# A change to a kernel

A Trainium2 kernel in raw Bass. Each change is traced through the code before it is run; then its result is given, and at the end why.

## The inputs

From the reference program:

~~~python
D_MODEL = 1024
BATCH = 1
SEQ = 1024
DEPTH = 2
DEC_BATCH = 8
DEC_SEQ = 1
PAST_LEN = 4096
PAGE_SIZE = 128
N_A_LAYERS = DEPTH // 2
N_B_LAYERS = DEPTH - N_A_LAYERS
HEAD_DIM = 64
A_GROUPS = ((128, 1), (512, 4), (2048, 16))
N_GROUPS = len(A_GROUPS)
A_HEADS = D_MODEL // (2 * HEAD_DIM)
B_HEADS = D_MODEL // HEAD_DIM
B_KV_HEADS = 2
B_WINDOW = 128
D_FF = 2816
CONV_W = 3
ROPE_THETA = 10000.0
EPS = 1e-6
BLOCK = 128
kernel_name = "yoco_dilated_swa_sink_convffn_step"
_drawn_inputs = setup_inputs
def setup_inputs(seed: int = 0) -> dict:
    key = jax.random.key(seed)
    ks = iter(jax.random.split(key, 40))
    def nrm(shape, scale):
        return scale * jax.random.normal(next(ks), shape, jnp.float32)
    def gain(shape):
        return 1.0 + 0.05 * jax.random.normal(next(ks), shape, jnp.float32)
    def a_cache(window):
        return nrm((N_A_LAYERS, DEC_BATCH, 2, min(window, PAST_LEN), A_HEADS, HEAD_DIM), 1.0)
    tap_bias = (jnp.arange(CONV_W) == CONV_W - 1).astype(jnp.float32)[None, :, None]
    return {
        "x_prompt": nrm((BATCH, SEQ, D_MODEL), 1.0),
        "x_sample": nrm((DEC_BATCH, DEC_SEQ, D_MODEL), 1.0),
        "cache_a_kv_w128": a_cache(A_GROUPS[0][0]),
        "cache_a_kv_w512": a_cache(A_GROUPS[1][0]),
        "cache_a_kv_w2048": a_cache(A_GROUPS[2][0]),
        "cache_b_kv": nrm((DEC_BATCH, 2, min(B_WINDOW, PAST_LEN), B_KV_HEADS, HEAD_DIM), 1.0),
        "state_ffn_conv": nrm((DEPTH, DEC_BATCH, CONV_W - 1, 2 * D_FF), 1.0),
        "attn_norm_g": gain((DEPTH, D_MODEL)),
        "ffn_norm_g": gain((DEPTH, D_MODEL)),
        "a_w_in": nrm((N_A_LAYERS, D_MODEL, 3 * N_GROUPS * A_HEADS * HEAD_DIM), D_MODEL ** -0.5),
        "a_q_norm_g": gain((N_A_LAYERS, N_GROUPS, HEAD_DIM)),
        "a_k_norm_g": gain((N_A_LAYERS, N_GROUPS, HEAD_DIM)),
        "a_w_out": nrm((N_A_LAYERS, A_HEADS * HEAD_DIM, D_MODEL), (A_HEADS * HEAD_DIM) ** -0.5),
        "b_kv_norm_g": gain((D_MODEL,)),
        "b_w_kv": nrm((D_MODEL, 2 * B_KV_HEADS * HEAD_DIM), D_MODEL ** -0.5),
        "b_k_norm_g": gain((HEAD_DIM,)),
        "b_w_q": nrm((N_B_LAYERS, D_MODEL, B_HEADS * HEAD_DIM), D_MODEL ** -0.5),
        "b_q_norm_g": gain((N_B_LAYERS, HEAD_DIM)),
        "b_sinks": nrm((N_B_LAYERS, B_HEADS), 1.0),
        "b_w_out": nrm((N_B_LAYERS, B_HEADS * HEAD_DIM, D_MODEL), (B_HEADS * HEAD_DIM) ** -0.5),
        "ffn_w_up": nrm((DEPTH, D_MODEL, 2 * D_FF), D_MODEL ** -0.5),
        "ffn_conv_w": nrm((DEPTH, CONV_W, 2 * D_FF), 0.3) + tap_bias,
        "ffn_conv_b": nrm((DEPTH, 2 * D_FF), 0.02),
        "ffn_w_down": nrm((DEPTH, D_FF, D_MODEL), D_FF ** -0.5),
    }
def setup_inputs(seed=0):
    import zlib
    import numpy as np
    out = dict(_drawn_inputs(seed))
    spreads = {}
    factors = {'a_q_norm_g': 7.068, 'b_q_norm_g': 8.0, 'b_sinks': 7.785}
    for name, (base, spread) in spreads.items():
        noise = np.random.default_rng([zlib.crc32(name.encode()), seed]).standard_normal(out[name].shape)
        drawn = base * np.exp(spread * noise) if base else spread * noise
        out[name] = __import__('jax').numpy.asarray(drawn.astype(out[name].dtype))
    for name, factor in factors.items():
        out[name] = (out[name] * factor).astype(out[name].dtype)
    return out
~~~

## The kernel

This version passes the check below. Parts that the changes do not touch are left out, as marked.

~~~python
from contextlib import ExitStack
import numpy as np
import concourse.bass as bass
from concourse import mybir
F32 = mybir.dt.float32
F32R = mybir.dt.float32r
BF16 = mybir.dt.bfloat16
ALU = mybir.AluOpType
ACT = mybir.ActivationFunctionType
AX_X = mybir.AxisListType.X
P = 128
D = 1024
KC = D // P
SEQ = 1024
NS = 8
T = SEQ + NS
NT = 3
TH = T // NT
# ... lines 19 to 23 left out
NG = len(GROUPS)
A_PAIRS = 4
B_CHUNKS = 8
EPS = 1e-6
SCALE = HD ** -0.5
# ... lines 29 to 31 left out
A_CHUNKS = 36
NTILE = SEQ // P
U_QKV = RING
U_AOUT = U_QKV + A_CHUNKS
U_FFN0 = U_AOUT + 8
FFN_TURNS = FC // 2
FFN_UNITS = 6 * FFN_TURNS
U_KV = U_FFN0 + FFN_UNITS
U_BQ = U_KV + 2
U_BOUT = U_BQ + B_CHUNKS
U_FFN1 = U_BOUT + 8
U_END = U_FFN1 + FFN_UNITS
# ... lines 44 to 49 left out
def shape_constants():
# ... lines 51 to 61 left out
    spread = [i % 16 * 8 + i // 16, i // 32 * 32 + i % 16 * 2 + i % 32 // 16]
    valid = []
    for q in (x[:, None] for x in spread):
# ... lines 65 to 67 left out
    for n, v in enumerate(valid):
# ... lines 69 to 82 left out
def build(nc, a, outs):
    with ExitStack() as ctx:
        def sb(name, shape, dt=F32):
            return ctx.enter_context(nc.sbuf_tensor(name, shape, dt))
        def sem(name):
            return ctx.enter_context(nc.semaphore(name))
        hT = sb("hT", [P, KC, T])
        xh = sb("xh", [P, KC, T], F32R)
        xl = sb("xl", [P, KC, T], F32R)
# ... lines 92 to 102 left out
        rinv = sb("rinv", [P, T])
        norm_g = sb("norm_g", [P, 5, KC])
        head_g = sb("head_g", [P, 46])
        eps = sb("eps", [P, 1])
# ... lines 107 to 113 left out
        acc = ctx.enter_context(nc.psum_tensor("acc", [P, 6, 512], F32))
        aux = ctx.enter_context(nc.psum_tensor("aux", [P, 2, 512], F32))
        ident = cst[:, C_ID:C_ID + P]
        ones = cst[:, C_ONES:C_ONES + P]
# ... lines 118 to 142 left out
        lo_ready = sem("lo_ready")
        w_used = sem("w_used")
        n_sq = sem("n_sq")
        n_mm = sem("n_mm")
        n_stat = sem("n_stat")
        n_add = sem("n_add")
        n_x = sem("n_x")
        n_hi = sem("n_hi")
        n_lo = sem("n_lo")
        n_lo_odd = sem("n_lo_odd")
        third_full = sem("third_full")
        acc_evac = sem("acc_evac")
        sq_split = sem("sq_split")
        qg_split = sem("qg_split")
        aux_split = sem("aux_split")
        ssq_ready = sem("ssq_ready")
        rot_ready = sem("rot_ready")
        ln_done = sem("ln_done")
        r_ready = sem("r_ready")
        rot_used = sem("rot_used")
        qk_step = sem("qk_step")
        chunk_out = sem("chunk_out")
        stored = [sem(f"stored{i}") for i in range(2)]
        res_full = sem("res_full")
        h_added = sem("h_added")
        first_full = sem("first_full")
# ... lines 169 to 174 stand in the diff
        fhi_ready = sem("fhi_ready")
        flo_ready = sem("flo_ready")
        tail_turned = sem("tail_turned")
        tail_set = sem("tail_set")
        tail_out = sem("tail_out")
        y_turned = sem("y_turned")
        y_set = sem("y_set")
        y_out = [sem(f"y_out{i}") for i in range(2)]
        copied = sem("copied")
        chain = sem("chain")
        class Dilated:
            def __init__(self):
                self.k_in = [sem(f"a_k_in{i}") for i in range(3)]
                self.q_in = [sem(f"a_q_in{i}") for i in range(2)]
                self.v_in = [sem(f"a_v_in{i}") for i in range(2)]
# ... lines 190 to 236 left out
        class Sample:
            def __init__(self, p, slots):
# ... lines 239 to 252 left out
                self.spread = sem(f"{p}_spread")
# ... lines 254 to 256 left out
        ZA, ZB = Sample("sa", 4), Sample("sb", 2)
# ... lines 258 to 267 left out
        def split_hi(act, u0, m=0, i=0):
            slot, u, use = unit_at(u0, m, i)
            act.wait_ge(w_landed[slot], 16 * use)
            act.wait_ge(w_used, u - RING + 1)
            act.copy(w_hi[:, slot, :], w_raw[:, slot, :]).then_inc(hi_ready, 1)
        def split_ahead(act, u0, m=0, i=0):
            if m or u0 + 2 < U_END:
                split_hi(act, u0 + 2, m, i)
        def split_lo(pool, u0, m=0, i=0):
            slot, u, _ = unit_at(u0, m, i)
            pool.wait_ge(hi_ready, u + 1)
            pool.tensor_tensor(w_lo[:, slot, :], w_raw[:, slot, :], w_hi[:, slot, :].bitcast(F32),
                               ALU.subtract).then_inc(lo_ready, 1)
        def units_pool(pool, u0, u1):
            loops = (u1 - u0) // RING
            if loops:
                with pool.Fori(0, loops) as i:
                    for e in range(RING):
                        split_lo(pool, u0 + e, RING, i)
            for u in range(u0 + RING * loops, u1):
                split_lo(pool, u)
        def product(pe, out, whi, wlo, ahi, alo, first, last):
            pe.matmul(out, whi, ahi, start=first, stop=False)
            pe.matmul(out, whi, alo, start=False, stop=False)
            return pe.matmul(out, wlo, ahi, start=False, stop=last)
# ... lines 293 to 305 stand in the diff
            return acc[:, 3 * (n % 2):3 * (n % 2) + 3, 0:TH]
        def wcols(w, c, width=P):
            return w.rearrange("(k p) (c n) -> p k c n", p=P, n=width)[:, :, c, :]
        w_in = a["a_w_in"].rearrange("l k n -> (l k) n")
        w_aout = a["a_w_out"].rearrange("l k n -> (l k) n")
        w_q = a["b_w_q"].rearrange("l k n -> (l k) n")
        w_bout = a["b_w_out"].rearrange("l k n -> (l k) n")
        XS = 4
        x_stage = carve(*[1024] * XS)
        y_stage = x_stage[0:2]
        conv_stage = carve(7 * T, 512, 512, 1024, 1024)[1:]
        cw_stage, st_stage = conv_stage[0:2], conv_stage[2:4]
        xp = a["x_prompt"].rearrange("b s d -> (b s) d")
        xsm = a["x_sample"].rearrange("b s d -> (b s) d")
        def rows_in_sp(sp):
# ... lines 321 to 332 left out
        def gains_sp(sp):
            gains = [a["attn_norm_g"][0], a["ffn_norm_g"][0], a["b_kv_norm_g"], a["attn_norm_g"][1],
                     a["ffn_norm_g"][1]]
            for n, g in enumerate(gains):
# ... lines 337 to 401 left out
        def rows_in_dve(v):
            v.memset(head_rows, 1.0).then_inc(gain_rows_set, 1)
            for n in range(NTILE + 1):
                v.wait_ge(x_turned, n + 1)
                rows = P if n < NTILE else NS
                for b in range(2):
                    v.tensor_copy(hT[:, 4 * b:4 * b + 4, P * n:P * n + rows],
# ... lines 409 to 412 left out
            v.tensor_copy(norm_g[:].rearrange("p n k -> p (n k)"), aux[:, 1, 64:64 + 5 * KC]).then_inc(gains_set, 1)
# ... lines 414 to 422 left out
        def consts_dve(v):
            v.memset(eps[:], EPS).then_inc(const_set, 1)
# ... lines 425 to 433 left out
            v.tensor_scalar(neg_sink[:], neg_sink[:], -1.0, None, ALU.mult).then_inc(const_set, 1)
            v.wait_ge(gains_set, 2)
            v.tensor_scalar(sink_col[:], sink_col[:], 1.0 / SCALE, None, ALU.mult).then_inc(const_set, 1)
# ... lines 437 to 439 left out
        def wait_normed(eng, n, k):
            eng.wait_ge((n_lo, n_lo_odd)[k % 2], KC // 2 * n + k // 2 + 1)
        def norm_lo(eng, n, k):
            eng.wait_ge(n_hi, 8 * n + k + 1)
            eng.tensor_tensor(xl[:, k, :], xf_n[k % XF], xh[:, k, :].bitcast(F32), ALU.subtract) \
                .then_inc((n_lo, n_lo_odd)[k % 2], 1)
        def norm_pool(pool, n):
            for k in range(1, KC, 2):
                norm_lo(pool, n, k)
        sq_n0, sq_n1, sq_sum = carve(7000, T, T, T)[1:]
        sq_n = [sq_n0, sq_n1]
        STAT = {0: 0, 1: 1, 2: 2, 4: 3}
        def square_act(act, n, k, ready):
            ready(act)
            if k > 1:
                act.wait_ge(n_add, 7 * STAT[n] + k - 2)
            act.activation(sq_sum if k == 0 else sq_n[k % 2], hT[:, k, :], ACT.Square).then_inc(n_sq, 1)
        def square_dve(v, n, k):
            v.wait_ge(n_sq, 8 * STAT[n] + k + 1)
            if k:
                v.wait_ge(n_add, 7 * STAT[n] + k - 1)
                v.tensor_tensor(sq_sum, sq_sum, sq_n[k % 2], ALU.add).then_inc(n_add, 1)
# ... lines 462 to 477 stand in the diff
                v.wait_ge(n_stat, 2 * STAT[n] + 2)
            for k in range(KC):
                if k >= XF:
                    wait_normed(v, n, k - XF)
                v.scalar_tensor_tensor(xf_n[k % XF], hT[:, k, :], norm_g[:, n, k:k + 1], rinv[:],
                                       ALU.mult, ALU.mult).then_inc(n_x, 1)
                if k % 2:
                    norm_lo(v, n, k - 1)
        CONV_AT = 27
        FIRST_SPLIT = 29
        CH = 2
        CH_B = CH + A_CHUNKS
        Q_B = 24
        qg, sq_p, rr, ob0, ob1, t1b, t2b, lnb = carve(T, T, T, T, T, 2 * TH, 2 * TH, 2 * TH)
        outb = [ob0, ob1]
        sq_hi, qg_hi, sq_lo, qg_lo = f_hi[:, 0, :], f_hi[:, 1, :], f_lo[:, 0, :], f_lo[:, 1, :]
        def third(x, t):
            return x[:, TH * t:TH * t + TH]
        def counts_pe(pe):
            pe.sem_inc(w_used, RING)
# ... lines 498 to 501 left out
        def proj_normed(pe, c, u0, n):
            pe.wait_ge(lo_ready, u0 + 1)
            pe.wait_ge(acc_evac, 3 * c - 3)
            for t, mm in enumerate(normed_product(pe, u0 % RING, n)):
                mm.then_inc(w_used if t == NT - 1 else third_full, 1)
        def proj_main(pe, c, k, u0, m, i, t):
# ... lines 508 to 513 left out
            for j in range(KC):
                mm = product(pe, acc_set(k)[:, t, :], w1[:, j, :], w2[:, j, :], third(xh[:, j, :], t),
                             third(xl[:, j, :], t), j == 0, j == KC - 1)
            mm.then_inc(w_used if t == NT - 1 else third_full, 1)
        def proj_aux(pe, c, q, t):
            for bank, m, hi, lo, n, used, ready in (
# ... lines 520 to 523 left out
                pe.matmul(aux[:, bank, 0:TH], m, third(hi, t), start=True, stop=False)
                pe.matmul(aux[:, bank, 0:TH], m, third(lo, t), start=False, stop=True) \
                    .then_inc(ready, 1)
        def proj_evac(act, c, k, u0, m, i, t, gain):
# ... lines 528 to 530 left out
            else:
                act.wait_ge(w_used, u + 1)
            act.wait_ge(chunk_out, 3 * c + t - 2)
            if gain is not None:
                act.activation(third(sq_p, t), acc_set(k)[:, t, :], ACT.Square)
                act.activation(third(qg, t), acc_set(k)[:, t, :], ACT.Copy, scale=gain).then_inc(acc_evac, 1)
                act.wait_ge(acc_evac, 3 * c + t + 1)
                act.copy(third(sq_hi, t), third(sq_p, t)).then_inc(sq_split, 1)
            else:
                act.copy(third(qg, t), acc_set(k)[:, t, :]).then_inc(acc_evac, 1)
        def proj_stat(act, q, t):
# ... lines 542 to 544 left out
            act.activation(s, aux[:, 0, 0:TH], ACT.Ln, bias=eps[:], scale=1.0 / HD).then_inc(ln_done, 1)
            act.wait_ge(ln_done, 3 * q + t + 1)
            act.activation(third(rr, t), s, ACT.Exp, scale=-0.5).then_inc(r_ready, 1)
        def proj_split(v, c, q, t):
# ... lines 549 to 552 left out
            v.tensor_tensor(third(qg_lo, t), third(qg, t), third(qg_hi, t).bitcast(F32), ALU.subtract) \
                .then_inc(aux_split, 1)
            v.wait_ge(sq_split, n + 1)
            v.tensor_tensor(third(sq_lo, t), third(sq_p, t), third(sq_hi, t).bitcast(F32), ALU.subtract) \
                .then_inc(aux_split, 1)
        def proj_dve(v, c, k, q, t):
# ... lines 559 to 567 left out
            v.tensor_tensor(s1, third(qg, t), third(rope[:, 0, :], t), ALU.mult).then_inc(qk_step, 1)
            v.wait_ge(rot_ready, 3 * q + t + 1)
            v.tensor_tensor(s2, aux[:, 1, 0:TH], third(rope[:, 1, :], t), ALU.mult).then_inc(rot_used, 1)
# ... lines 571 to 575 left out
            v.tensor_tensor(third(outb[k], t), s1, third(rr, t), ALU.mult).then_inc(chunk_out, 1)
# ... lines 577 to 644 left out
        def proj_b_pe(pe):
            norm_pe(pe, 2)
            proj_normed(pe, CH_B, U_KV, 2)
            for t in range(NT):
                proj_main(pe, CH_B + 1, 1, U_KV + 1, 0, 0, t)
# ... lines 650 to 657 left out
        def proj_b_act(act):
            split_ahead(act, U_KV)
            for t in range(NT):
                proj_evac(act, CH_B, 0, U_KV, 0, 0, t, head_g[:, 36:37])
            split_ahead(act, U_KV + 1)
            for t in range(NT):
                proj_stat(act, Q_B, t)
                proj_evac(act, CH_B + 1, 1, U_KV + 1, 0, 0, t, None)
            act.wait_ge(w_used, U_BQ)
# ... lines 667 to 675 left out
        def proj_b_dve(v):
# ... lines 677 to 683 left out
            norm_dve(v, 3)
# ... lines 685 to 692 left out
        def proj_b_sp(sp):
            for n in range(2 + B_CHUNKS):
                if n + 3 < 2 + B_CHUNKS:
                    load(sp, wcols(w_q, n + 1), U_KV + n + 3)
                else:
                    load(sp, wcols(w_bout, n + 3 - 2 - B_CHUNKS), U_KV + n + 3)
                store_chunk(sp, CH_B + n, n % 2, scratch[A_CHUNKS + n])
        ADDED = {"a": 0, 0: KC, "b": KC + KC * FFN_TURNS, 1: 2 * KC + KC * FFN_TURNS}
        def out_main(pe, n, banks, u0, half, kcs, parts, done):
# ... lines 702 to 705 left out
            for t in parts:
                for j in range(kcs):
                    mm = product(pe, banks[:, t - parts[0], :], w1[:, j, P * half:P * half + P],
                                 w2[:, j, P * half:P * half + P], third(xh[:, j, :], t), third(xl[:, j, :], t),
                                 j == 0, j == kcs - 1)
            mm.then_inc(done, 1)
        def add_to_h(v, n, k):
            v.tensor_tensor(thirds(hT[:, n, :]), thirds(hT[:, n, :]), acc_set(k), ALU.add).then_inc(h_added, 1)
        PIECES = 2 * KC
        def aout_first_pe(pe, n):
# ... lines 716 to 719 left out
            out_main(pe, n // 2, acc[:, 4 + n % 2:5 + n % 2, 0:TH], U_AOUT + n // 4, n // 2 % 2, 4, (n % 2,),
                     w_used if n % 4 == 3 else first_full)
        def aout_first_dve(v, n):
            if n % 4 == 3:
                v.wait_ge(w_used, U_AOUT + n // 4 + 1)
            else:
                v.wait_ge(first_full, 3 * (n // 4) + n % 4 + 1)
            h = third(hT[:, n // 2, :], n % 2)
            v.tensor_tensor(h, h, acc[:, 4 + n % 2, 0:TH], ALU.add).then_inc(first_added, 1)
        def aout_pe(pe):
            pe.wait_ge(ZA.fin, 1)
            for n in range(KC):
                if n >= 2:
                    pe.wait_ge(h_added, n - 1)
                out_main(pe, n, acc_set(n)[:, 2:3, :], U_AOUT + 4 + n // 2, n % 2, 4, (2,),
                         w_used if n % 2 else res_full)
        def aout_act(act):
            for n in range(3, 8):
                split_ahead(act, U_AOUT + n)
                if n >= 4:
# ... lines 740 to 747 stand in the diff
                    v.wait_ge(res_full, n // 2 + 1)
                else:
                    v.wait_ge(w_used, U_AOUT + 4 + n // 2 + 1)
                h = third(hT[:, n, :], 2)
# ... lines 752 to 758 stand in the diff
            for n in range(KC):
                if n >= 2:
                    pe.wait_ge(h_added, ADDED["b"] + n - 1)
                out_main(pe, n, acc_set(n), U_BOUT + n, 0, KC, (0, 1, 2), w_used)
        def bout_act(act):
            for n in range(KC):
# ... lines 765 to 778 stand in the diff
        u_ext, c_out = [ug, uv], [cg, cv]
        UPS = 4 * FFN_TURNS
        CONV_STEPS = 4
        TURN_STEPS = 4 * CONV_STEPS
        LAST = FFN_TURNS - 1
        class Turn:
            def __init__(self, l, i, last):
                self.l, self.i, self.last = l, i, last
                self.m = 0 if last else 6
                self.off = 6 * i if last else 0
                self.ii = 0 if last else i
                self.unit0 = [U_FFN0, U_FFN1][l]
                self.up = UPS * l + 4 * i
                self.added = ADDED[l] + KC * i
                self.res = 4 + 7 * FFN_TURNS * l + 7 * i
# ... lines 794 to 804 left out
        def up_pe(pe, unit, k):
# ... lines 806 to 809 left out
            for t in range(NT):
                for j in range(KC):
                    mm = product(pe, acc_set(k)[:, t, :], w1[:, j, :], w2[:, j, :], third(xh[:, j, :], t),
                                 third(xl[:, j, :], t), j == 0, j == KC - 1)
            mm.then_inc(w_used, 1)
        def ffn_turn_pe(pe, z):
            pe.wait_ge(h_added, z.added - 1)
            up_pe(pe, z.unit(1), 1)
            pe.wait_ge(h_added, z.added)
# ... lines 819 to 828 left out
            def down(n, e, t):
                s = slots[e]
                return product(pe, acc_set(k0 + n)[:, t, :], w_hi[:, s, P * n:P * n + P],
# ... lines 832 to 837 left out
                for t in range(NT):
                    down(n, 0, t)
            pe.wait_ge(flo_ready, z.f + 2)
            for n in range(KC):
                if n >= 2:
                    pe.wait_ge(h_added, z.added + n - 1)
                elif not z.last:
                    pe.wait_ge(up_evac, z.up + n + 4)
                for t in range(NT):
                    if n >= early:
                        m0 = down(n, 0, t)
                    m1 = down(n, 1, t)
                if n < KC - 1:
                    m1.then_inc(res_full, 1)
                else:
# ... lines 853 to 859 stand in the diff
            mm.then_inc(w_used, 1)
            turns(pe, l, ffn_turn_pe)
            pe.wait_ge(conv_out, UPS * (l + 1))
            pe.wait_ge(tail_set, 2 * l)
            for s in range(5):
                mm = pe.transpose(aux[0:4 * FC, s // 4, P * (s % 4):P * (s % 4) + P],
                                  u_tail[:, 2 * s:2 * s + 2, :].rearrange("p a c -> p (a c)"), ident)
            mm.then_inc(tail_turned, 1)
        def up_evac_act(act, z, o, which, k):
            act.wait_ge(w_used, z.no(o) + 1)
            act.wait_ge(conv_out, z.up + o - 1)
            act.copy(thirds(u_ext[which][:, 2:U1]), acc_set(k)).then_inc(up_evac, 1)
        def gate_act(act, z, e):
            act.wait_ge(conv_out, z.up + 2 * e + 1)
            act.wait_ge(f_raw, z.f + e)
            act.activation(ebuf, cg, ACT.Silu).then_inc(e_ready, 1)
            act.wait_ge(f_raw, z.f + e + 1)
            act.wait_ge(w_used, z.no(1))
            act.copy(f_hi[:, e, :], fbuf).then_inc(fhi_ready, 1)
        def ffn_turn_act(act, z):
# ... lines 880 to 892 left out
            if z.last and z.l == 0:
                for k in range(KC):
                    square_act(act, 2, k, lambda e: e.wait_ge(h_added, ADDED["b"] - KC + k + 1))
            split_ahead(act, *z.unit(z.d0 + 1))
        def ffn_act(act, l):
            norm_act(act, 1 + 3 * l)
            act.preload_act_table_set("silu_and_others")
            u0 = [U_FFN0, U_FFN1][l]
            split_ahead(act, u0)
            act.wait_ge(w_used, u0 + 1)
            act.copy(thirds(u_ext[GATE][:, 2:U1]), acc_set(0)).then_inc(up_evac, 1)
            turns(act, l, ffn_turn_act)
            if l == 0:
                act.preload_act_table_set("natural_log_exp_and_others")
        def conv_dve(v, l, n, which, ch, s, products):
            u, c = u_ext[which], c_out[which]
            w = [cw[:, l, t, bass.ds(ch, 1)] for t in range(4)]
            state = [st_T[:, l, :, bass.ds(ch + 2 * FC * t, 1)] for t in range(2)]
# ... lines 911 to 916 stand in the diff
            v.scalar_tensor_tensor(c[:, 0:SEQ], u[:, 1:SEQ + 1], w[1], c[:, 0:SEQ], ALU.mult, ALU.add) \
                .then_inc(conv_step, 1)
            v.scalar_tensor_tensor(cs, state[1], w[1], cs, ALU.mult, ALU.add).then_inc(conv_step, 1)
            v.wait_ge(conv_step, s + 2)
            v.scalar_tensor_tensor(c[:, 0:SEQ], u[:, 0:SEQ], w[0], c[:, 0:SEQ], ALU.mult, ALU.add) \
                .then_inc(conv_step, 1)
            v.wait_ge(conv_step, s + 3)
            v.scalar_tensor_tensor(cs, state[0], w[0], cs, ALU.mult, ALU.add).then_inc(conv_out, 1)
        def gated_dve(v, z, e):
            v.wait_ge(conv_out, z.up + 2 * e + 2)
            v.wait_ge(e_ready, z.f + e + 1)
            v.wait_ge(flo_ready, z.f + e)
            v.tensor_tensor(fbuf, cv, ebuf, ALU.mult).then_inc(f_raw, 1)
            v.wait_ge(fhi_ready, z.f + e + 1)
            v.tensor_tensor(f_lo[:, e, :], fbuf, f_hi[:, e, :].bitcast(F32), ALU.subtract).then_inc(flo_ready, 1)
        def ffn_turn_dve(v, z):
# ... lines 933 to 936 left out
            conv_dve(v, l, z.up + 2, GATE, g + 1, s, z.f + 1)
            conv_dve(v, l, z.up + 3, VAL, FC + g + 1, s + CONV_STEPS, z.f + 1)
            gated_dve(v, z, 1)
            s += 2 * CONV_STEPS
            k0 = 0 if z.last else 1
            for n in range(KC):
                if n < KC - 1:
                    v.wait_ge(res_full, z.res + n + 1)
                else:
                    v.wait_ge(w_used, z.no(z.d0 + 1) + 1)
                add_to_h(v, n, k0 + n)
                if z.last and l == 0 and n:
                    square_dve(v, 2, n - 1)
            if not z.last:
                conv_dve(v, l, z.up + 4, GATE, g + 2, s, z.f + 2)
# ... lines 952 to 963 stand in the diff
            v.wait_ge(tail_out, 16 * TAILS * l)
            v.tensor_copy(tail_sb[0:4 * FC, 0:512], aux[0:4 * FC, 0, :]).then_inc(tail_set, 1)
            v.tensor_copy(tail_sb[0:4 * FC, 512:640], aux[0:4 * FC, 1, 0:P]).then_inc(tail_set, 1)
        TAILS = 1 + NS
        up_w = [a["ffn_w_up"][l] for l in range(2)]
        def down_unit(l, c):
            return a["ffn_w_down"][l].rearrange("(c p) (k n) -> c p k n", p=P, k=1)[c]
        CACHE_PIECES = (A_PAIRS, B_CHUNKS, 2 * FFN_TURNS + 1)
        ROW = 8 * HD
        caches = [a["cache_a_kv_w128"], a["cache_a_kv_w512"], a["cache_a_kv_w2048"]]
        out_caches = [outs["a_w128_sample"], outs["a_w512_sample"], outs["a_w2048_sample"]]
        def copy_piece(sp, g, n):
            kept, pieces = (GROUPS[g][0] - 1) * ROW, CACHE_PIECES[g]
            src = caches[g][0].rearrange("s x w h d -> (s x) (w h d)")[:, ROW:]
            dst = out_caches[g][0].rearrange("s x w h d -> (s x) (w h d)")[:, 0:kept]
# ... lines 979 to 990 left out
        def ffn_sp(sp, l):
            load(sp, wcols(up_w[l], 0), [U_FFN0, U_FFN1][l])
# ... lines 993 to 1002 left out
        STEPS_A = NG * NS // 2
# ... lines 1004 to 1009 left out
        s_qh, s_ql = [x[0:NS, 4:6, :].rearrange("p k t -> p (k t)")[:, 0:NG * CROW] for x in (xh, xl)]
        s_sel = xh[0:NS, 6, 0:NS * P].rearrange("p (s n) -> p s n", n=P)
# ... lines 1012 to 1029 left out
        a_og = [rope[:, 0, 0:SEQ], rope[:, 1, 0:SEQ], rinv[:, 0:SEQ]]
        k_stage = [w_raw[:, 1, 0:512], w_raw[:, 1, 512:1024]]
        assert U_AOUT % RING == 0
# ... lines 1033 to 1108 left out
        def rows_a(x, what):
# ... lines 1110 to 1114 left out
            return xh[:, r, 0:SEQ], xl[:, r, 0:SEQ]
# ... lines 1116 to 1154 left out
        def attn_a_loads(sp, x, what):
            if what == "q":
                if x > 1:
                    sp.wait_ge(DA.kq_lo, 2 * x)
                else:
                    sp.wait_ge(lo_ready, U_AOUT)
                sp.dma_start(raw_a(x, "q"), rows_in_scratch(0, x)).then_inc(DA.q_in[1], 16)
                return
            if x == 1:
                sp.wait_ge(lo_ready, U_AOUT + 1)
            elif x == 2:
                sp.wait_ge(w_used, U_AOUT)
# ... lines 1167 to 1170 left out
        def attn_a_sp(sp):
            outs_g = [outs["a_w128_prompt"], outs["a_w512_prompt"], outs["a_w2048_prompt"]]
            for k in range(-AHEAD, A_STEPS):
# ... lines 1174 to 1179 left out
                for x in range(1, A_GRP):
                    if k == (first_a(x - 1) + 2 if x > 1 else -3):
                        if x > 1:
                            wait_job(sp, ("v", x - 1, 1))
                        else:
                            sp.wait_ge(w_used, U_AOUT)
# ... lines 1186 to 1233 left out
        def scores_a_pe(pe, u):
# ... lines 1235 to 1242 left out
            for _, _, qc, kc, c, w in tiles_a(u):
                for n, (q, key) in enumerate(((qh, kh), (ql, kh), (qh, kl))):
# ... lines 1245 to 1324 left out
        def sample_rows_dve(v_, g):
# ... lines 1326 to 1331 left out
            v_.tensor_tensor(s_ql[:, q], bank_a(("sq", g))[0:NS, :], s_qh[:, q].bitcast(F32), ALU.subtract) \
# ... lines 1333 to 1356 left out
        def mask_a_dve(v_, u, e):
# ... lines 1358 to 1368 left out
            for _, t, _, _, c, w in tiles[per * e:per * e + per]:
                m0 = 4 * P if g == 2 else 2 * P * g + 2 * P - w
                mask = masks[:, m0:m0 + w]
                for h in range(2):
                    v_.tensor_tensor_reduce(a_s[:, u % 3, h, c:c + w], acc[:, 2 * (u % 2) + h, c:c + w], mask,
                                            scale=-SCALE, scalar=top[:], op0=ALU.add, op1=ALU.min,
# ... lines 1375 to 1417 left out
        def shares_pool(pool, i):
# ... lines 1419 to 1422 left out
            pool.tensor_tensor(a_e, n, a_min.unsqueeze(1).to_broadcast([16, NG, P]), ALU.subtract) \
                .then_inc(DA.w_step, 1)
        def shares_act(act, i):
            act.wait_ge(DA.w_step, 7 * i + 3)
            act.activation(a_e, a_e, ACT.Exp, scale=-1.0).then_inc(DA.w_exp, 1)
        def sums_pool(pool, i):
            d, s = a_st[:, :, 1, :], 7 * i + 3
            pool.wait_ge(DA.w_exp, 3 * i + 1)
            pool.tensor_tensor(d, d, a_e, ALU.mult).then_inc(DA.w_step, 1)
# ... lines 1432 to 1435 left out
        def sums_act(act, i):
            act.wait_ge(DA.w_step, 7 * i + 6)
            act.activation(a_min, a_min, ACT.Ln).then_inc(DA.w_exp, 1)
            act.wait_ge(DA.w_exp, 3 * i + 2)
            act.activation(a_min, a_min, ACT.Exp, scale=-1.0).then_inc(DA.w_exp, 1)
        def weights_pool(pool, i):
            pool.wait_ge(DA.w_exp, 3 * i + 3)
            pool.tensor_tensor(a_e, a_e, a_min.unsqueeze(1).to_broadcast([16, NG, P]), ALU.mult).then_inc(DA.w_step, 1)
        def weigh_dve(v_, i, g):
            for half in range(2):
# ... lines 1446 to 1451 left out
                v_.tensor_tensor(a_og[g][:, cols] if g else a_mix[:, cols], a_og[g][:, cols],
                                 bank_a(("w", i, g, half)), ALU.mult).then_inc(DA.out_dve, 1)
        def key_rows_dve(v_, n):
# ... lines 1455 to 1459 left out
            else:
                v_.wait_ge(lo_ready, U_AOUT + 2)
# ... lines 1462 to 1487 left out
        def split_a_act(act, x, what):
# ... lines 1489 to 1492 left out
            elif x:
                act.wait_ge(w_used, U_AOUT)
# ... lines 1495 to 1497 left out
        def split_a_lo(pool, x, what):
            hi, lo = rows_a(x, what)
            pool.wait_ge(DA.kq_hi, 2 * x + (what == "q") + 1)
            for to, of, h in zip(views_a(x, what, lo, True), views_a(x, what, raw_a(x, what), False),
                                 views_a(x, what, hi, True)):
                ins = pool.tensor_tensor(to, of, h.bitcast(F32), ALU.subtract)
            ins.then_inc(DA.kq_lo, 1)
        def exps_a_act(act, u, e):
# ... lines 1506 to 1509 left out
            for n in range(per * e, per * e + per):
                _, t, _, _, c, w = tiles[n]
                for h in range(2):
                    act.wait_ge(DA.masked, masked_to(u - 1) + 2 * n + h + 1)
                    y = a_s[:, u % 3, h, c:c + w]
                    act.activation(y, y, ACT.Exp, bias=stat_col(i, g, 0, h, t), scale=-1.0,
# ... lines 1516 to 1521 left out
        def mixed_act(act, i, half):
            cols = slice(HALF * half, HALF * half + HALF)
            act.wait_ge(DA.mixed, 4 * i + 2 + half + 1)
            act.copy(xh[:, i, cols], a_mix[:, cols]).then_inc(DA.o_hi, 1)
# ... lines 1526 to 1551 left out
        def attn_a_pool(pool):
            for k in range(-AHEAD, A_STEPS):
# ... lines 1554 to 1572 left out
                if 0 <= i < A_PAIRS and r == 9:
                    for half in range(2):
                        cols = slice(HALF * half, HALF * half + HALF)
                        pool.wait_ge(DA.o_hi, 2 * i + half + 1)
                        pool.tensor_tensor(xl[:, i, cols], a_mix[:, cols], xh[:, i, cols].bitcast(F32),
                                           ALU.subtract).then_inc(DA.o_lo, 1)
# ... lines 1579 to 1589 left out
        def attn_b_sp(sp):
            sp.wait_ge(w_used, U_BQ + B_CHUNKS)
# ... lines 1592 to 1596 left out
            def queries(c):
                sp.dma_start(xl[:, c, 0:SEQ].bitcast(F32), scratch[A_CHUNKS + 2 + c, :, 0:SEQ]) \
# ... lines 1599 to 1611 left out
        def kq_split(what, c):
            if what == "k":
                return f_hi[:, c, 0:SEQ], f_lo[:, c, 0:SEQ]
            return xh[:, c, 0:SEQ], xl[:, c, 0:SEQ]
# ... lines 1616 to 1620 left out
        def split_b_lo(v, n):
            hi, lo = kq_split(*split_order()[n])
            v.wait_ge(WB.kq_hi, n + 1)
            v.tensor_tensor(lo, lo.bitcast(F32), hi.bitcast(F32), ALU.subtract).then_inc(WB.kq_lo, 1)
# ... lines 1625 to 1630 left out
        def scores_b_pe(pe, u):
# ... lines 1632 to 1638 left out
            for e in range(2):
                t = 2 * v + e
                cols = key_cols(t)
                for n, (q, key) in enumerate(((xh, f_hi), (xl, f_hi), (xh, f_lo))):
# ... lines 1643 to 1693 left out
        def mask_b_dve(v_, u):
# ... lines 1695 to 1700 left out
            for e in range(2):
# ... lines 1702 to 1704 left out
                for h in range(2):
                    mask = masks[:, 5 * P + cols.start:5 * P + cols.stop]
                    v_.tensor_tensor_reduce(b_s[:, v, e, h, cols],
                                            acc[:, 2 * (u % 2) + h, 2 * P * e + cols.start:2 * P * e + 2 * P], mask,
                                            scale=-SCALE, scalar=neg_sink[:, 2 * c + h:2 * c + h + 1],
                                            op0=ALU.add, op1=ALU.min, accum_out=b_negm[:, v, e, h:h + 1]) \
                        .then_inc(WB.masked, 1)
        def attn_b_dve(v_):
# ... lines 1713 to 1724 left out
            for k in range(UNITS_B + 5):
# ... lines 1726 to 1734 left out
                if 0 <= k - 4 < UNITS_B and (k - 4) % 2:
                    c, b = divmod((k - 4) // 2, 2)
                    v_.wait_ge(WB.o_hi, 2 * c + b + 1)
                    v_.tensor_tensor(xl[:, c, 512 * b:512 * b + 512], aux[:, b, :],
                                     xh[:, c, 512 * b:512 * b + 512].bitcast(F32), ALU.subtract).then_inc(WB.o_lo, 1)
                if 0 <= k - 2 < UNITS_B and k % 2:
                    probs_out(v_, v_.tensor_copy, k - 2, 1, WB.pt_second_dve)
        def scale_b(eng, u, e, h, done):
            x = b_s[:, u % 4, e, h, key_cols(2 * (u % 4) + e)]
            eng.tensor_scalar(x, x, b_rec[:, u % 4, e, h:h + 1], None, ALU.mult).then_inc(done, 1)
# ... lines 1745 to 1758 left out
        def attn_b_act(act):
            split_b_act(act, 0)
            split_b_act(act, 1)
            for k in range(UNITS_B + 5):
                if 0 <= k - 4 < UNITS_B and (k - 4) % 2:
                    c, b = divmod((k - 4) // 2, 2)
                    act.wait_ge(WB.pv, 8 * c + 4 * b + 4)
                    act.copy(xh[:, c, 512 * b:512 * b + 512], aux[:, b, :]).then_inc(WB.o_hi, 1)
                for e in range(2):
                    if k < UNITS_B:
                        c, v, kv = unit_b(k)
                        c0 = key_cols(2 * v + e).start
                        for h in range(2):
                            act.wait_ge(WB.masked, 5 * k + 2 * e + h + 2)
                            x = b_s[:, v, e, h, c0:2 * P + 1]
                            act.activation(x, x, ACT.Exp, bias=b_negm[:, v, e, h:h + 1], scale=-1.0,
# ... lines 1775 to 1790 left out
        def cache_rows_sp(sp, n):
            w, (g, s2) = n // STEPS_A, divmod(n % STEPS_A, NS // 2)
            m = n - RS
            if 0 <= m < STEPS_A:
                sp.wait_ge(ZA.multiplied, m + 1)
            elif m >= 0:
                sp.wait_ge(ZA.pe, m - STEPS_A + 1)
            src = caches[g][0, 2 * s2:2 * s2 + 2, w].rearrange("s (n d) h e -> n d s (h e)", d=GROUPS[g][1])
            sp.dma_start(s_ring[n % RS], src[:, 0]).then_inc(ZA.cache[n % RS], 16)
        def sample_a_sp(sp):
# ... lines 1801 to 1805 left out
            for n in (2, 3, 4):
                load(sp, wcols(w_aout, n % 4, 2 * P), U_AOUT + n)
# ... lines 1808 to 1810 left out
            for n in range(RS, 2 * STEPS_A):
# ... lines 1812 to 1817 left out
        def spread_pe(pe, n):
# ... lines 1819 to 1829 left out
            mm.then_inc(ZA.spread, 1)
        def sample_first_pe(pe):
# ... lines 1832 to 1836 left out
            for g in range(NG):
                for h in range(2):
                    pe.matmul(aux[32 * h:32 * h + 32, 1, g:g + 1],
                              s_prod[HD * h:HD * h + HD, 32 * g:32 * g + 32], ones[HD * h:HD * h + HD, 0:1],
                              start=True, stop=True)
        def sample_a_pe(pe):
            for n in range(STEPS_A):
# ... lines 1844 to 1847 left out
                b = n - (STEPS_A - 2 * NG)
# ... lines 1849 to 1854 left out
            pe.wait_ge(ZA.summed, STEPS_A)
# ... lines 1856 to 1864 left out
            for n in range(STEPS_A):
                g, s2 = divmod(n, NS // 2)
                r = STEPS_A + n
# ... lines 1868 to 1894 left out
        def sample_first_dve(v):
            v.wait_ge(DA.scored, A_UNITS)
            v.tensor_copy(s_sel, ident[0:NS, 0:NS].unsqueeze(2).to_broadcast([NS, NS, P])).then_inc(ZA.prep, 1)
            v.tensor_tensor(s_prod.rearrange("p (c s) -> p c s", s=NS), s_cols[:, 0:12, :], s_cols[:, 12:24, :],
                            ALU.mult).then_inc(ZA.prep, 1)
# ... lines 1900 to 1903 left out
        def sample_steps_dve(v, n0, n1):
            for n in range(n0, n1):
                v.wait_ge(ZA.cache[n % RS], 16 * (n // RS + 1))
                v.wait_ge(ZA.spread, n + 1)
                if n >= 2:
                    v.wait_ge(ZA.summed, n - 1)
                v.tensor_tensor(s_mul[n % 2].rearrange("p (a n) -> p a n", a=2), s_ring[n % RS],
                                acc[:, 2 * n % 4:2 * n % 4 + 2, :], ALU.mult).then_inc(ZA.multiplied, 1)
# ... lines 1912 to 1915 left out
        def sample_a_dve(v):
            sample_steps_dve(v, 2, STEPS_A)
            v.wait_ge(DA.o_lo, 2 * A_PAIRS)
            head_sums(v, STEPS_A - 1)
# ... lines 1920 to 1925 left out
            v.tensor_scalar(s_red[0:64, 1:2], s_red[0:64, 0:1], -SCALE, None, ALU.mult).then_inc(ZA.step, 1)
# ... lines 1927 to 1929 left out
            v.tensor_scalar(s_all[0:64, :], s_all[0:64, :], s_red[0:64, 3:4], None, ALU.mult).then_inc(ZA.step, 1)
            v.wait_ge(ZA.step, 6)
            for g in range(NG):
                ins = v.tensor_scalar(s_dg[0:64, 64 * g:64 * g + 64], ident[0:64, 0:64],
                                      s_all[0:64, 384 + g:385 + g], None, ALU.mult)
# ... lines 1935 to 1941 left out
            v.wait_ge(ZA.pe, STEPS_A + 1)
# ... lines 1943 to 1948 left out
            v.tensor_tensor(xl[:, 0:4, SEQ:T], s_of.rearrange("p (c s) -> p c s", s=NS),
                            xh[:, 0:4, SEQ:T].bitcast(F32), ALU.subtract).then_inc(ZA.fin, 1)
        def sample_a_act(act):
            split_ahead(act, U_AOUT)
            act.wait_ge(DA.o_lo, 2 * A_PAIRS)
            for b in range(2 * NG):
                if b == 0:
                    split_ahead(act, U_AOUT + 1)
                act.wait_ge(ZA.moved, b + 1)
                act.copy(s_kvn[0:NS, CROW * b:CROW * b + CROW], aux[0:NS, 0, :]).then_inc(ZA.kept, 1)
            split_ahead(act, U_AOUT + 2)
            act.wait_ge(ZA.step, 4)
            act.activation(s_all[0:64, :], s_all[0:64, :], ACT.Exp, bias=s_red[0:64, 1:2], scale=SCALE,
                           accum_out=s_red[0:64, 2:3]).then_inc(ZA.act, 1)
            act.wait_ge(ZA.step, 12)
            act.copy(xh[:, 0:4, SEQ:T], s_of.rearrange("p (c s) -> p c s", s=NS)).then_inc(ZA.act, 1)
# ... lines 1965 to 1972 left out
        def sample_b_sp(sp):
# ... lines 1974 to 1977 left out
            for w, x in enumerate((b_k, b_v)):
# ... lines 1979 to 1986 left out
        def sample_b_pe(pe):
# ... lines 1988 to 2000 left out
            pe.matmul(aux[:, 1, 0:1], b_prod, ones[:, 0:1], start=True, stop=True)
# ... lines 2002 to 2018 left out
        def sample_b_dve(v):
# ... lines 2020 to 2027 left out
            v.tensor_tensor(b_prod.rearrange("p (h s) -> p h s", s=NS), b_qb,
                            b_cols[:, 0, :].unsqueeze(1).to_broadcast([P, NH, NS]), ALU.mult).then_inc(ZB.prep, 1)
# ... lines 2030 to 2047 left out
            v.tensor_scalar(b_red[:, 1:2], b_red[:, 0:1], -SCALE, None, ALU.mult).then_inc(ZB.step, 1)
# ... lines 2049 to 2051 left out
            v.tensor_scalar(b_all, b_all, b_red[:, 3:4], None, ALU.mult).then_inc(ZB.step, 1)
            v.wait_ge(ZB.step, 9)
            v.tensor_scalar(b_dg, ident, b_all[:, P:P + 1], None, ALU.mult).then_inc(ZB.step, 1)
# ... lines 2055 to 2065 left out
            v.tensor_tensor(xl[:, :, SEQ:T], b_of, xh[:, :, SEQ:T].bitcast(F32), ALU.subtract).then_inc(ZB.fin, 1)
        def sample_b_act(act):
            act.wait_ge(ZB.step, 7)
            act.activation(b_all, b_all, ACT.Exp, bias=b_red[:, 1:2], scale=SCALE,
                           accum_out=b_red[:, 2:3]).then_inc(ZB.act, 1)
            act.wait_ge(ZB.step, 16)
            act.copy(xh[:, :, SEQ:T], b_of).then_inc(ZB.act, 1)
        yp = outs["y_prompt"].rearrange("b s d -> (b s) d")
        ys = outs["y_sample"].rearrange("b s d -> (b s) d")
        def rows_out_pe(pe):
            pe.wait_ge(h_added, ADDED[1] + KC * FFN_TURNS)
            for n in range(NTILE + 1):
# ... lines 2078 to 2080 left out
                for c in range(KC):
                    mm = pe.transpose(acc[0:rows, (2 * n + c // 4) % 6, P * (c % 4):P * (c % 4) + P],
                                      hT[:, c, P * n:P * n + rows], ident)
# ... lines 2084 to 2109 left out
        def _(sp):
# ... lines 2111 to 2117 left out
            for n in range(5, 8):
                load(sp, wcols(w_aout, n % 4, 2 * P), U_AOUT + n)
            ffn_sp(sp, 0)
            for n in range(3):
                load(sp, wcols([a["b_w_kv"], a["b_w_kv"], w_q][n], [0, 1, 0][n]), U_KV + n)
# ... lines 2123 to 2128 left out
            for n in range(3, KC):
                load(sp, wcols(w_bout, n), U_BOUT + n)
# ... lines 2131 to 2135 left out
            sp.wait_ge(y_out[1], 16 * 4)
            sp.wait_ge(tail_out, 16 * TAILS * 2)
            sp.wait_ge(ZA.out, 16 * 6)
            sp.wait_ge(ZB.out, 16 * 4)
            for x in range(2):
                sp.wait_ge(DA.k_out[x], 16 * 2 * A_PAIRS)
                sp.wait_ge(DA.v_out[x], 16 * 13 * A_PAIRS // 2)
            sp.wait_ge(copied, 16 * COPIES)
        @block.gpsimd
        def _(pool):
            pool.sem_inc(lo_ready, RING)
            units_pool(pool, U_QKV, U_QKV + 2)
            norm_pool(pool, 0)
            units_pool(pool, U_QKV + 2, U_QKV + FIRST_SPLIT + 2)
            split_a_lo(pool, 0, "k")
# ... lines 2151 to 2167 stand in the diff
            counts_act(act)
            split_hi(act, U_QKV)
            split_hi(act, U_QKV + 1)
            act.wait_ge(const_set, CONSTS_SET)
            for k in range(KC):
                square_act(act, 0, k, lambda e: e.wait_ge(h_set, 2 * (NTILE + 1)))
            norm_act(act, 0)
            proj_a_act(act)
            attn_a_act(act)
            sample_a_act(act)
            aout_act(act)
            ffn_act(act, 0)
            norm_act(act, 2)
            act.wait_ge(tail_out, 16 * TAILS)
            proj_b_act(act)
# ... lines 2183 to 2187 left out
        def _(v):
# ... lines 2189 to 2191 left out
            for k in range(KC):
                square_dve(v, 0, k)
            norm_dve(v, 0)
# ... lines 2195 to 2201 left out
            norm_dve(v, 2)
# ... lines 2203 to 2211 left out
        def _(pe):
# ... lines 2213 to 2215 left out
            norm_pe(pe, 0)
# ... lines 2217 to 2234 left out
OUTPUTS = [
    ("y_prompt", (1, SEQ, D)), ("y_sample", (NS, 1, D)),
# ... lines 2237 to 2257 left out
~~~

## The check

Each version is built for the chip and then run in the instruction-level simulator with its race detector on. The run must end, and the outputs must be finite and agree with the reference within bounds. A version can fail by a data race, a semaphore race, a deadlock, NaN or inf, wrong values, a read of memory that it has not written, or a refusal by the build. The simulator fills memory that was never written with NaN and refuses most reads of bytes that still belong to an earlier tile.

## Change 1, to the kernel above

~~~diff
--- before.py
+++ after.py
@@ -169,6 +169,7 @@
         first_added = sem("first_added")
         up_evac = sem("up_evac")
         conv_step = sem("conv_step")
+        u_scaled = sem("u_scaled")
         conv_out = sem("conv_out")
         e_ready = sem("e_ready")
         f_raw = sem("f_raw")
@@ -293,13 +294,34 @@
         def normed_product(pe, slot, n):
             w1 = w_hi[:, slot, :].rearrange("p (k n) -> p k n", n=P)
             w2 = w_lo[:, slot, :].rearrange("p (k n) -> p k n", n=P)
-            for j in range(KC):
-                wait_normed(pe, n, j)
+            for e, j in enumerate(split_rows(n)):
+                wait_normed(pe, n, e)
+                if e == STAT_AT and n in LATE:
+                    norm_pe(pe, n)
                 for t in range(NT):
                     mm = product(pe, acc_set(0)[:, t, :], w1[:, j, :], w2[:, j, :],
-                                 xh[:, j, TH * t:TH * t + TH], xl[:, j, TH * t:TH * t + TH], j == 0, j == KC - 1)
-                    if j == KC - 1:
+                                 xh[:, j, TH * t:TH * t + TH], xl[:, j, TH * t:TH * t + TH], e == 0, e == KC - 1)
+                    if e == KC - 1:
                         yield mm
+        LATE, STAT_AT = (1, 4), 6
+        def split_rows(n):
+            return [4, 5, 6, 7, 0, 1, 2, 3] if n == 1 else range(KC)
+        def split_hi_act(act, n, e):
+            k = split_rows(n)[e]
+            if n == 1:
+                act.wait_ge(h_added, k + 1)
+                act.wait_ge(ZA.spread, STEPS_A)
+                if k < 4:
+                    act.wait_ge(w_used, U_FFN0)
+            else:
+                act.wait_ge(w_used, U_FFN1)
+                act.wait_ge(h_added, ADDED["b"] + k + 1)
+            act.activation(xh[:, k, :], hT[:, k, :], ACT.Copy, scale=norm_g[:, n, k:k + 1]).then_inc(n_hi, 1)
+        def split_lo_dve(v, n, e):
+            k = split_rows(n)[e]
+            v.wait_ge(n_hi, 8 * n + e + 1)
+            v.scalar_tensor_tensor(xl[:, k, :], hT[:, k, :], norm_g[:, n, k:k + 1], xh[:, k, :].bitcast(F32),
+                                   ALU.mult, ALU.subtract).then_inc((n_lo, n_lo_odd)[e % 2], 1)
         def thirds(x):
             return x.rearrange("p (t n) -> p t n", n=TH)
         def acc_set(n):
@@ -462,16 +484,16 @@
         def norm_act(act, n):
             if n in STAT:
                 act.wait_ge(n_mm, STAT[n] + 1)
-                act.activation(thirds(rinv[:]), acc_set(0), ACT.Ln, bias=eps[:], scale=1.0 / D).then_inc(n_stat, 1)
+                act.activation(thirds(rinv[:]), acc_set(n in LATE), ACT.Ln, bias=eps[:], scale=1.0 / D).then_inc(n_stat, 1)
                 act.wait_ge(n_stat, 2 * STAT[n] + 1)
                 act.activation(rinv[:], rinv[:], ACT.Exp, scale=-0.5).then_inc(n_stat, 1)
-            for k in range(KC):
+            for k in range(KC if n not in LATE else 0):
                 act.wait_ge(n_x, 8 * n + k + 1)
                 act.copy(xh[:, k, :], xf_n[k % XF]).then_inc(n_hi, 1)
         def norm_pe(pe, n):
             pe.wait_ge(n_add, 7 * STAT[n] + 7)
             for t in range(NT):
-                mm = pe.matmul(acc_set(0)[:, t, :], ones, sq_sum[:, TH * t:TH * t + TH], start=True, stop=True)
+                mm = pe.matmul(acc_set(n in LATE)[:, t, :], ones, sq_sum[:, TH * t:TH * t + TH], start=True, stop=True)
             mm.then_inc(n_mm, 1)
         def norm_dve(v, n):
             if n in STAT:
@@ -740,8 +762,15 @@
                     for k in (2 * n - 10, 2 * n - 9):
                         if k >= 0:
                             square_act(act, 1, k, lambda e: e.wait_ge(h_added, k + 1))
-            for k in (KC - 2, KC - 1):
-                square_act(act, 1, k, lambda e: e.wait_ge(h_added, k + 1))
+                    if n == 7:
+                        split_hi_act(act, 1, 0)
+                        split_hi_act(act, 1, 1)
+            split_hi_act(act, 1, 2)
+            square_act(act, 1, KC - 2, lambda e: e.wait_ge(h_added, KC - 1))
+            for e in range(3, KC):
+                split_hi_act(act, 1, e)
+                if e == 4:
+                    square_act(act, 1, KC - 1, lambda e: e.wait_ge(h_added, KC))
         def aout_dve(v):
             for n in range(KC):
                 if n % 2 == 0:
@@ -752,7 +781,12 @@
                 v.tensor_tensor(h, h, acc_set(n)[:, 2, :], ALU.add).then_inc(h_added, 1)
                 if n:
                     square_dve(v, 1, n - 1)
-            square_dve(v, 1, KC - 1)
+                if n >= 6:
+                    split_lo_dve(v, 1, n - 6)
+            for e in range(2, KC):
+                split_lo_dve(v, 1, e)
+                if e == 5:
+                    square_dve(v, 1, KC - 1)
         def bout_pe(pe):
             pe.wait_ge(WB.o_lo, 2 * B_CHUNKS)
             pe.wait_ge(ZB.fin, 1)
@@ -765,14 +799,20 @@
                 split_ahead(act, U_BOUT + n)
                 if n:
                     square_act(act, 4, n - 1, lambda e: e.wait_ge(h_added, ADDED["b"] + n))
-            square_act(act, 4, KC - 1, lambda e: e.wait_ge(h_added, ADDED["b"] + KC))
+            for e in range(KC):
+                split_hi_act(act, 4, e)
+                if e == 2:
+                    square_act(act, 4, KC - 1, lambda e: e.wait_ge(h_added, ADDED["b"] + KC))
         def bout_dve(v):
             for n in range(KC):
                 v.wait_ge(w_used, U_BOUT + n + 1)
                 add_to_h(v, n, n % 2)
                 if n:
                     square_dve(v, 4, n - 1)
-            square_dve(v, 4, KC - 1)
+            for e in range(KC):
+                split_lo_dve(v, 4, e)
+                if e == 3:
+                    square_dve(v, 4, KC - 1)
         U1 = T + 2
         ug, uv, cg, cv, ebuf, fbuf, tail_sb = carve(U1, U1, T, T, T, T, 640)
         GATE, VAL = 0, 1
@@ -853,7 +893,6 @@
                     m0.then_inc(w_used, 1)
                     m1.then_inc(w_used, 1)
         def ffn_pe(pe, l):
-            norm_pe(pe, 1 + 3 * l)
             u0 = [U_FFN0, U_FFN1][l]
             pe.wait_ge(lo_ready, u0 + 1)
             *_, mm = normed_product(pe, u0 % RING, 1 + 3 * l)
@@ -911,6 +950,8 @@
             cs = c[:, SEQ:T].unsqueeze(2)
             v.wait_ge(up_evac, n + 1)
             v.wait_ge(f_raw, products)
+            v.tensor_tensor(u[:, 2:U1], u[:, 2:U1], rinv[:], ALU.mult).then_inc(u_scaled, 1)
+            v.wait_ge(u_scaled, n + 1)
             v.tensor_scalar(c[:, 0:T], u[:, 2:U1], w[2], w[3], ALU.mult, ALU.add).then_inc(conv_step, 1)
             v.tensor_copy(u_tail[:, :, bass.ds(ch, 1)], u[:, SEQ:U1].unsqueeze(2))
             v.wait_ge(conv_step, s + 1)
@@ -952,12 +993,10 @@
             elif l == 0:
                 square_dve(v, 2, KC - 1)
         def ffn_dve(v, l):
-            norm_dve(v, 1 + 3 * l)
-            for k in (KC - 2, KC - 1):
-                wait_normed(v, 1 + 3 * l, k)
             for n in range(2):
                 v.memset(u_ext[n][:, 0:2], 0.0).then_inc(chain, 1)
             v.wait_ge(chain, 2 * (l + 1))
+            v.wait_ge(n_stat, 2 * STAT[1 + 3 * l] + 2)
             conv_dve(v, l, UPS * l, GATE, 0, TURN_STEPS * FFN_TURNS * l, 2 * FFN_TURNS * l)
             turns(v, l, ffn_turn_dve)
             v.wait_ge(tail_turned, l + 1)
@@ -2151,17 +2190,13 @@
             split_a_lo(pool, 0, "q")
             units_pool(pool, U_QKV + FIRST_SPLIT + 2, U_AOUT + 2)
             attn_a_pool(pool)
-            units_pool(pool, U_AOUT + 2, U_FFN0 + 2)
-            norm_pool(pool, 1)
-            units_pool(pool, U_FFN0 + 2, U_KV + 2)
+            units_pool(pool, U_AOUT + 2, U_KV + 2)
             norm_pool(pool, 2)
             units_pool(pool, U_KV + 2, U_BQ + 2)
             norm_pool(pool, 3)
             units_pool(pool, U_BQ + 2, U_BOUT + 2)
             attn_b_pool(pool)
-            units_pool(pool, U_BOUT + 2, U_FFN1 + 2)
-            norm_pool(pool, 4)
-            units_pool(pool, U_FFN1 + 2, U_END)
+            units_pool(pool, U_BOUT + 2, U_END)
         @block.scalar
         def _(act):
             act.preload_act_table_set("natural_log_exp_and_others")
~~~

### Trace

1. Hunks in order.
- `u_scaled`: new semaphore.
- `normed_product`: iterates `split_rows(n)`. At `e == 6` for n in `LATE` = (1, 4) it calls `norm_pe`. `split_hi_act` and `split_lo_dve` write `xh`/`xl` unnormalised, incrementing `n_hi` and `n_lo`/`n_lo_odd`.
- `norm_act`/`norm_pe`: for LATE the statistic uses `acc_set(1)`, banks 3 to 5, and the copy loop is skipped.
- `aout_act`, `aout_dve`, `bout_act`, `bout_dve`: splits interleaved with squares.
- `ffn_pe`: loses `norm_pe`.
- `conv_dve`: scales `u` by `rinv` in place.
- `ffn_dve`: loses `norm_dve` and two `wait_normed`; gains an `n_stat` wait.
- gpsimd: loses `norm_pool(1)` and `norm_pool(4)`.

2. Do the interleaved splits of norm 1 hang on themselves? ACT in `aout_act` at n = 7 does squares 4 and 5, then splits e = 0, 1 (rows 4, 5, `h_added` 5, 6). Next come e = 2 (row 6, `h_added` 7), square 6, e = 3, e = 4, square 7, then e = 5 to 7. DVE at n = 6 adds row 6 (`h_added` 7), does `square_dve` 5, then `split_lo_dve` e = 0 on `n_hi` 9. ACT issues that split after square 5, which waits for `n_add >= 7 + 3`, met by `square_dve` 3. At n = 7 DVE adds (`h_added` 8); `square_dve` 6 waits for `n_sq` 15, and ACT square 6 needs only `h_added` 7 and `n_add` 11. DVE e = 5 needs `n_hi` 14, behind ACT square 7, which waits for `n_add` 12; `square_dve` 6 makes it 13. No cycle here.

3. May the splits overwrite rows still being read? Rows 0 to 3 of `xh` are operands of `aout_pe`; `if k < 4: act.wait_ge(w_used, U_FFN0)` waits for its last unit. The low half follows through `n_hi`. Rows 4 to 6 held `s_qh`, `s_ql`, `s_sel`; `act.wait_ge(ZA.spread, STEPS_A)` covers the spread matmuls. Some of the other readers lie in left-out lines. For n = 4, `w_used >= U_FFN1` covers all of `bout_pe`.

4. Are the new operands legal? The ACT copy takes a [P,1] SBUF scale, `norm_g[:, n, k:k + 1]`. The DVE op has two SBUF tensor inputs at partition 0 and a [P,1] scalar. Both are ordinary forms with no PSUM write. Every byte named has a writer: `norm_g` comes from `rows_in_dve`, and `rinv` from `norm_act`, awaited by `n_stat >= 2 * STAT + 2`.

5. Is the arithmetic kept? The product of g·h with W is linear, and `rinv` is per token, replicated over partitions by the `ones` matmul. Multiplying `u[:, 2:U1]` by `rinv` before the convolution therefore restores the normalised projection. The first two zero columns are outside the slice. `u_scaled` gains 1 per `conv_dve`, and n runs 0, 1, 2 and so on, so `n + 1` matches. The tail copy reads `u` after that wait, so it sees scaled values.

6. Is `acc_set(1)` free around `norm_pe` at e = 6? `norm_pe` waits for `n_add` 14, which follows the DVE add of row 7, the last reader of bank 5. Then ACT runs Ln on banks 3 to 5. PE goes on with `pe.wait_ge(h_added, z.added - 1)`, i.e. 7, and `up_pe(pe, z.unit(1), 1)` into the same banks. Value 7 was reached before Ln, so this wait does not order the write behind the read. `up_pe` has left-out lines (806 to 809) that may or may not carry another wait, so this remains possible but not established.

7. `n_lo`/`n_lo_odd`: norm 0 leaves 4 on each. `split_lo_dve` adds four to each in norm 1, and `wait_normed(pe, 1, e)` asks for 4 + e//2 + 1. `n_hi`: norm 0 gives 8 and norm 1's `split_hi_act` gives 16. Both remain aligned with n.

8. Which counters did the removed `norm_dve(v, 1 + 3 * l)` feed? Besides `n_lo`, its loop held `ALU.mult, ALU.mult).then_inc(n_x, 1)`, eight increments per norm. Neither `split_hi_act` nor `split_lo_dve` increments `n_x`. The consumer keeps `act.wait_ge(n_x, 8 * n + k + 1)` for n not in LATE, i.e. 0, 2, 3. Is the base adjusted for the missing norm 1? The wait is a context line, unchanged.

9. By hand: norm 0 takes `n_x` to 8, matching 1 to 8. Norm 1 adds nothing. In norm 2, DVE k = 0 makes `n_x` 9 and k = 1 makes it 10. Then `if k % 2: norm_lo(v, n, k - 1)` waits for `n_hi >= 8 * 2 + 0 + 1` = 17. `n_hi` stands at 16, and its 17th increment is ACT's `copy` after `n_x >= 17`. ACT waits for 17 while DVE is stopped at 10 at most. If `XF` were 1, DVE would stop at 9 on `wait_normed`. Even a DVE that never stopped would reach only 16 in norm 2.

10. Can another engine release either side? Printed `n_x` increments exist only in `norm_dve`, and `n_hi` increments only in `norm_act` and `split_hi_act`. The later `norm_dve(v, 3)` sits behind norm 2 on DVE, and `split_hi_act(4, ...)` sits behind it on ACT. Pool in `norm_pool(pool, 2)` waits for `n_hi` 18 and PE for `n_lo`, so both stop as well. The cycle has no exit and depends on no timing.

11. Weighing: the hang at norm 2, after the first FFN, is certain on every schedule. The `acc` banks 3 to 5 reuse of step 6 comes earlier in the run and could be reported as a race if the left-out lines of `up_pe` add no wait, but it is not established by printed lines. Values are unlikely to be reached at all. The forecast is a deadlock: ACT on `n_x` 17 and DVE on `n_hi` 17.

Verdict before the run: it deadlocks (chance of passing: 2 in 100).

### Result

The version failed with a data race.

~~~text
PsumBankConflict: PSUM bank conflict (core 0): PE WRITE(acc) and the earlier Activation READ(acc) both use PSUM bank 3, partitions 0-31, and nothing orders them: the earlier instruction is Activation instruction #781 and engine PE is only synchronized with Activation instructions through #780.
Prior Instruction I-2924 : ACT Activation wait:S[n_mm]>=2 out=[dt.float32@rinv_set:[[1032, 128], [1, 1032]]] in=[dt.float32@acc_set+1536:[[3072, 128], [512, 3], [1, 344]], dt.float32@eps_set:[[1, 128], [1, 1]], 0.0009765625, 0] func=ActivationFunctionType.Ln  update:S[n_stat]++1
Current Instruction I-12964 :  PE Matmult wait:S[lo_ready]>=R[PE_tmp_12961] out=[dt.float32@acc_set+1536:[[3072, 128], [1, 344]]] in=[dt.float32r@xh_set:[[8256, 128], [1, 344]], dt.float32r@w_hi_set:[[3072, 128], [1, 128]]] start_tensor_calc=True stop_tensor_calc=False tile_size=(128, 128) tile_position=(0, 0) 
~~~

## Trying a fix

Step 6 found this: activation #781, I-2924, is Ln reading banks 3 to 5 at `n_mm` 2; I-12964 is `up_pe` overwriting bank 3. The change's `acc_set(n in LATE)` exposed it. PE needs Ln's `n_stat` before `turns`, in both layers; the `n_x` base of steps 8 to 10 needs mending too.

~~~diff
--- before.py
+++ after.py
@@ -489,5 +489,5 @@
                 act.activation(rinv[:], rinv[:], ACT.Exp, scale=-0.5).then_inc(n_stat, 1)
             for k in range(KC if n not in LATE else 0):
-                act.wait_ge(n_x, 8 * n + k + 1)
+                act.wait_ge(n_x, 8 * (n - (n > 1)) + k + 1)
                 act.copy(xh[:, k, :], xf_n[k % XF]).then_inc(n_hi, 1)
         def norm_pe(pe, n):
@@ -898,4 +898,5 @@
             *_, mm = normed_product(pe, u0 % RING, 1 + 3 * l)
             mm.then_inc(w_used, 1)
+            pe.wait_ge(n_stat, 2 * STAT[1 + 3 * l] + 1)
             turns(pe, l, ffn_turn_pe)
             pe.wait_ge(conv_out, UPS * (l + 1))
~~~

PE waits for `n_stat` 3 and 7, the counts that the two late Ln reads bring; `norm_pe` has already fed them, so no cycle forms. Norms 0, 2 and 3 now wait for `n_x` from 1, 9 and 17, as `norm_dve` supplies. The risk is a left-out wait on `n_x` with the old base, or a hazard in the second layer, which the failed run never reached. A pass is likelier than not. Chance of passing: 83 in 100.

The patched version passed the check.

The run confirms that the two hunks together pass; the version was not run on a chip. The `n_stat` wait cures the fault: it counts only up to the Ln in each layer and leaves the Exp free. It gives up only the overlap that was the fault, between the next product and the Ln. The early splits and the late `rinv` stay. The `n_x` hunk follows from the counts, but no run tested it alone.

## Why change 1 failed

The rule is in the Trainium skill's page on PSUM: two engines must not use one bank and quadrant at once. The chip does not arbitrate; a collision raises an error and mostly spoils the read. Whether the two overlap on a chip is not run, but the order is missing there too. Before the change, `n_x`, `n_hi` and `n_lo` followed `rinv`, so the first product already waited for the Ln.

The trace in hindsight. Step 6 reached the pair but left it "possible but not established", resting on left-out lines of `up_pe`. The printed code made it likely: `up_pe(pe, unit, k)` receives no norm number, the kernel before the change had no need of such a wait, and the change adds no PE wait on `n_stat`. The run settled it.

Step 11 ranked the hang first because it is certain, and so forecast the wrong failure, although the step itself placed the bank reuse earlier. The race detector asks for an order, so it reports a missing one at the first write, before norm 2.

Steps 8 to 10 hold on recount, but no run shows that hang: the first run stopped before it, and the patched version already carries the corrected base, `8 * (n - (n > 1)) + k + 1`, which gives 9 for the first row of norm 2.

To carry over. When a change moves a PSUM intermediate to other banks, or drops waits that ordered later accesses behind its reader, check that the next access by another engine to the same bank and quadrant is ordered after that read. Then recount every cumulative semaphore fed by a removed loop.
